# A change to a kernel

A Trainium2 kernel in raw Bass. Each change is traced through the code before it is run; then its result is given, and at the end why.

## The inputs

From the reference program:

~~~python
D_MODEL = 1024
BATCH = 1
SEQ = 1024
DEPTH = 2
GRID_W = 64
CTX_LEN = 256
N_MOD = 6
EPS = 1e-6
ROPE_BASE = 10000.0
QBLK = 128
NEG_INF = -1e30
A_HEADS = 12
A_NOPE = 64
A_ROPE = 32
A_QK = A_NOPE + A_ROPE
A_V = 64
A_Q_LORA = 256
A_KV_LORA = 128
A_IN = A_Q_LORA + A_KV_LORA + A_ROPE
B_GROUPS = 4
B_GDIM = 64
B_WIDTH = B_GROUPS * B_GDIM
EVEN_IN = A_IN + B_WIDTH
EVEN_MIX = A_HEADS * A_V + B_WIDTH
C_HEADS = 12
C_KV_HEADS = 4
C_GROUP = C_HEADS // C_KV_HEADS
C_HDIM = 64
C_WINDOW = 128
C_QW = C_HEADS * C_HDIM
C_KW = C_KV_HEADS * C_HDIM
D_GROUPS = 4
D_GDIM = 64
D_WIDTH = D_GROUPS * D_GDIM
D_WINDOWS = (2, 4, 8, 16)
ODD_IN = C_QW + 2 * C_KW + D_WIDTH
ODD_MIX = C_QW + D_WIDTH
D_FF = 2816
CONV_W = 3
N_EVEN = (DEPTH + 1) // 2
N_ODD = DEPTH // 2
kernel_name = 'hybrid_mla_fnet_swa_pool_dit'
_drawn_inputs = setup_inputs
def setup_inputs(seed: int = 0) -> dict:
    key = jax.random.key(seed)
    ks = iter(jax.random.split(key, 32))
    D = D_MODEL
    def nrm(shape, scale):
        return jax.random.normal(next(ks), shape, jnp.float32) * scale
    def gain(shape):
        return 1.0 + nrm(shape, 0.02)
    return {
        'x': nrm((BATCH, SEQ, D), 1.0),
        'c': nrm((BATCH, D), 1.0),
        'ctx': nrm((BATCH, CTX_LEN, D), 1.0),
        'c_ctx': nrm((D,), 1.0),
        'mod_w': nrm((DEPTH, D, N_MOD * D), 0.5 * D ** -0.5),
        'mod_b': nrm((DEPTH, N_MOD * D), 0.01),
        'norm1_g': gain((DEPTH, D)),
        'norm2_g': gain((DEPTH, D)),
        'mla_w_in': nrm((N_EVEN, D, EVEN_IN), D ** -0.5),
        'mla_cq_g': gain((N_EVEN, A_Q_LORA)),
        'mla_ckv_g': gain((N_EVEN, A_KV_LORA)),
        'mla_w_uq': nrm((N_EVEN, A_Q_LORA, A_HEADS * A_QK), A_Q_LORA ** -0.5),
        'mla_w_ukv': nrm((N_EVEN, A_KV_LORA, A_HEADS * (A_NOPE + A_V)), A_KV_LORA ** -0.5),
        'mla_q_g': gain((N_EVEN, A_QK)),
        'mla_k_g': gain((N_EVEN, A_QK)),
        'fnet_w': nrm((N_EVEN, B_GROUPS, B_GDIM, B_GDIM), B_GDIM ** -0.5),
        'even_w_out': nrm((N_EVEN, EVEN_MIX, D), EVEN_MIX ** -0.5),
        'win_w_in': nrm((N_ODD, D, ODD_IN), D ** -0.5),
        'win_q_g': gain((N_ODD, C_HDIM)),
        'win_k_g': gain((N_ODD, C_HDIM)),
        'win_sink': nrm((N_ODD, C_KV_HEADS, C_GROUP), 0.5),
        'pool_w': nrm((N_ODD, D_GROUPS, D_GDIM, D_GDIM), D_GDIM ** -0.5),
        'pool_scale': 0.5 + nrm((N_ODD, D_WIDTH), 0.1),
        'odd_w_out': nrm((N_ODD, ODD_MIX, D), ODD_MIX ** -0.5),
        'ffn_up': nrm((DEPTH, D, 2 * D_FF), D ** -0.5),
        'ffn_conv_w': nrm((DEPTH, CONV_W, 2 * D_FF), CONV_W ** -0.5),
        'ffn_conv_b': nrm((DEPTH, 2 * D_FF), 0.01),
        'ffn_down': nrm((DEPTH, D_FF, D), D_FF ** -0.5),
    }
def setup_inputs(seed=0):
    import zlib
    import numpy as np
    out = dict(_drawn_inputs(seed))
    spreads = {}
    factors = {'ctx': 3.727,
     'mod_b': 4.363,
     'norm1_g': 8.0,
     'norm2_g': 6.51,
     'mla_cq_g': 8.0,
     'mla_ckv_g': 8.0,
     'mla_q_g': 8.0,
     'mla_k_g': 8.0,
     'win_q_g': 8.0,
     'win_k_g': 8.0,
     'win_sink': 8.0,
     'pool_scale': 4.642,
     'ffn_conv_b': 8.0}
    for name, (base, spread) in spreads.items():
        noise = np.random.default_rng([zlib.crc32(name.encode()), seed]).standard_normal(out[name].shape)
        drawn = base * np.exp(spread * noise) if base else spread * noise
        out[name] = __import__('jax').numpy.asarray(drawn.astype(out[name].dtype))
    for name, factor in factors.items():
        out[name] = (out[name] * factor).astype(out[name].dtype)
    return out
~~~

## The kernel

This version passes the check below. Parts that the changes do not touch are left out, as marked.

~~~python
from contextlib import ExitStack, contextmanager
from itertools import count
import numpy as np
import concourse.bass as bass
from concourse import mybir
F32 = mybir.dt.float32
BF16 = mybir.dt.bfloat16
F32R = mybir.dt.float32r
ALU = mybir.AluOpType
ACT = mybir.ActivationFunctionType
AX_X = mybir.AxisListType.X
ds = bass.ds
P = 128
D = 1024
KT = D // P
SEQ, CTX = 1024, 256
T = SEQ + CTX
GRID_W = 64
DEPTH = 2
N_MOD = 6
EPS = 1e-6
BANK = 512
CH = [(0, 512), (512, 1024), (1024, 1280)]
# ... lines 24 to 28 left out
C_GROUP = C_HEADS // C_KV
# ... lines 30 to 34 left out
N_CONST = 10 * P
(W_MODB, W_NG, W_CQG, W_CKVG, W_G0, W_G1, W_SINK, W_PS, W_FN, W_PW) = np.cumsum(
    [0, 192, 4 * KT * 2, 2, 1, 2, 2, 12, 2, 256]).tolist()
N_SMALL = W_PW + 256
def constants():
# ... lines 40 to 61 left out
    def rope(dim):
        n = dim // 4
        inv = np.float32(10000.0) ** (-np.arange(n, dtype=np.float32) / np.float32(n))
        row, col = (t // GRID_W).astype(np.float32), (t % GRID_W).astype(np.float32)
# ... lines 66 to 90 left out
def program(nc, a, out):
    ctx = ExitStack()
    with ctx:
        def sb(name, shape, dt=F32):
            return ctx.enter_context(nc.sbuf_tensor(name, shape, dt))
        held = []
        def sem(name):
            held.append(nc.alloc_semaphore(name))
            return held[-1]
# ... lines 100 to 103 left out
        X = sb("X", [P, KT, T])
        cst = sb("cst", [P, N_CONST])
        sml = sb("sml", [P, N_SMALL])
        mod = sb("mod", [P, DEPTH * N_MOD * KT, 2])
        gsc = sb("gsc", [P, DEPTH * 2 * KT, 2])
# ... lines 109 to 113 left out
        PS = ctx.enter_context(nc.psum_tensor("PS", [P, 8 * BANK], F32))
        BASE = -(-nc.sbuf_base // 32) * 32
        ARENA = (nc.sbuf_usable_end - BASE) // 4
        parts = count()
        O_ACC = ARENA - T
        O_SQ = ARENA - 4 * T
        def big(off, *shape):
            assert off + int(np.prod(shape)) <= ARENA, (off, shape, ARENA)
            t = nc.alloc_sbuf_tensor_at(f"part{next(parts)}", [P, *shape], F32, offset=BASE + 4 * off, align_bytes=4)
            return t[(slice(None),) * (1 + len(shape))]
        def place(name, off, *shape):
            assert off + int(np.prod(shape)) <= ARENA, (name, off, ARENA)
            return nc.alloc_sbuf_tensor_at(name, [P, *shape], F32R, offset=BASE + 4 * off)
        def ps(bank, n, rows=slice(0, P)):
            return PS[rows, bank * BANK:bank * BANK + n]
        ident = cst[:, C_IDENT:C_IDENT + P]
        ones = cst[:, C_ONES:C_ONES + P]
# ... lines 131 to 210 stand in the diff
                    dve.wait_ge(s["cst"], 32)
                    dve.tensor_copy(identb[:, :], ident).then_inc(s["dve"], 1)
                    for n, col in enumerate((C_GE, C_LE)):
                        dve.tensor_copy(maskb[:, n, :], cst[:, col:col + P]).then_inc(s["dve"], 1)
                    for n in range(2):
                        dve.tensor_scalar(rot0[:, n, :], cst[0:A_QK, C_R0:C_R0 + A_QK],
# ... lines 217 to 242 stand in the diff
                halves = uh, ul
                def square(act, k):
                    if k == 0:
                        act.preload_act_table_set("natural_log_exp_and_others")
                    if k >= 3:
# ... lines 248 to 259 stand in the diff
                            op = act.activation(uh[:, k, lo:hi], tt[k % 2][:, lo:hi], ACT.Identity,
                                                bias=moda(layer, 3 * which, k, v))
                        op.then_inc(s["uh"], 1)
                def pe(pe):
                    pe.wait_ge(s["sum"], KT - 1)
                    for c0, c1 in chunks:
                        mm = pe.matmul(PS[:, c0:c1], ones, acc[:, c0:c1], start=True, stop=True)
                    mm.then_inc(s["acc"], 1)
                def add(dve, k):
                    dve.wait_ge(s["sq"], k + 1)
                    if k >= 2:
                        dve.wait_ge(s["sum"], k - 1)
                    dve.tensor_tensor(acc[:, :n], acc[:, :n], sq[k % 2][:, :n], ALU.add).then_inc(s["sum"], 1)
                def dve_apply(dve):
                    dve.wait_ge(s["rinv"], 1)
                    def rest(k):
                        dve.wait_ge(s["uh"], k + 1)
                        for lo, hi, v in streams:
                            op = dve.scalar_tensor_tensor(
                                out=ul[:, k, lo:hi], in0=tt[k % 2][:, lo:hi], scalar=moda(layer, 3 * which, k, v),
                                in1=uh[:, k, lo:hi].bitcast(F32), op0=ALU.add, op1=ALU.subtract)
                        op.then_inc(s["ul"], 1)
                    for k in range(KT):
                        if k >= 2:
                            dve.wait_ge(s["ul"], k - 1)
                        for lo, hi, v in streams:
                            g = gsc[:, (2 * layer + which) * KT + k, v:v + 1]
                            op = dve.scalar_tensor_tensor(out=tt[k % 2][:, lo:hi], in0=X[:, k, lo:hi], scalar=g,
                                                          in1=lnb[:, lo:hi], op0=ALU.mult, op1=ALU.mult)
                        op.then_inc(s["t"], 1)
                        if k:
                            rest(k - 1)
                    rest(KT - 1)
            return parts
        def linear(tag, w, rhs, tiles, tokens, woff, take, source=None, norm=None, after=None, reload=False):
            rh, rl = rhs
# ... lines 296 to 302 left out
            W = [big(woff + b * D, KT, P) for b in range(2)]
            Wh = [place(tag + f"wh{b}", woff + (2 + b) * D, KT, P) for b in range(2)]
            Wl = [place(tag + f"wl{b}", woff + (4 + b) * D, KT, P) for b in range(2)]
            with ExitStack() as c2:
                s = {n: sem(tag + n) for n in
# ... lines 308 to 310 left out
                def _(sp):
                    def load(i, b):
                        sp.dma_start(W[b], w[ds(2 * i + b, 1)].rearrange("o p (k n) -> (o p) k n", k=KT))\
                            .then_inc(s[f"w{b}"], 16)
                    load(0, 0)
                    load(0, 1)
                    if reload:
                        sp.dma_start(X[:, :, :], a["xT"]).then_inc(s["x"], 16)
                    if tiles > 2:
                        with sp.Fori(1, tiles // 2) as i:
                            for b in range(2):
                                sp.wait_ge(s[f"low{b}"], i)
                                load(i, b)
                @block.scalar
                def _(act):
                    def high(b, i):
                        act.wait_ge(s[f"w{b}"], 16 * i + 16)
                        act.wait_ge(s[f"mm{b}"], i)
# ... lines 329 to 335 stand in the diff
                    def square(m):
                        if after and m >= 0:
                            act.wait_ge(s[f"taken{m % 2}"], m // 2 + 1)
                            after.square(act, m)
                    with each(act, tiles // 2 - 1) as trips:
                        for i in trips:
                            high(1, i)
                            square(2 * i - 1 if after else -1)
                            high(0, i + 1)
                            square(2 * i if after else -1)
                    high(1, tiles // 2 - 1)
# ... lines 347 to 349 left out
                def _(pe):
                    if norm:
                        norm.pe(pe)
                    ready = norm.sems["ul"] if norm else s["srcl"]
                    with pe.Fori(0, tiles // 2) as i:
                        for b in range(2):
                            chunks = [c for c in CH if c[0] < tokens[b]]
                            pe.wait_ge(s[f"low{b}"], i + 1)
                            pe.wait_ge(s[f"taken{b}"], i)
# ... lines 359 to 367 left out
                def _(dve):
                    def low(b, i):
                        dve.wait_ge(s[f"high{b}"], i + 1)
                        dve.tensor_tensor(Wl[b][:, :, :], W[b], Wh[b][:, :, :].bitcast(F32), ALU.subtract)\
                            .then_inc(s[f"low{b}"], 1)
                    def store(b, i):
                        dve.wait_ge(s[f"mm{b}"], i + 1)
                        take(dve, 2 * i + b, PS[:, 3 * b * BANK:3 * b * BANK + tokens[b]])\
                            .then_inc(s[f"taken{b}"], 1)
# ... lines 377 to 386 left out
                    def add(m):
# ... lines 388 to 404 left out
            def take(dve, m, y):
                for lo, hi, v in [x for x in STREAMS if x[0] < tokens]:
                    xs = X[:, ds(m, 1), lo:hi].rearrange("p o n -> p (o n)")
                    op = dve.scalar_tensor_tensor(out=xs, in0=y[:, lo:hi], scalar=moda(layer, which, m, v), in1=xs,
                                                  op0=ALU.mult, op1=ALU.add)
                return op
# ... lines 411 to 415 left out
        def ffn(layer, n, norm, after=None, stored=None):
# ... lines 417 to 420 left out
            with ExitStack() as c2:
# ... lines 422 to 427 left out
                uh, ul = norm.halves
                gh = buf(2, n, name="gh")
                gl = buf(2, n, name="gl")
                W = [buf(KT, P) for b in range(2)]
                Wh = [buf(KT, P, name=f"Wh{b}") for b in range(2)]
                Wl = [buf(KT, P, name=f"Wl{b}") for b in range(2)]
# ... lines 434 to 461 left out
                def _(sp):
                    def load(g, place):
                        t_, kind = PLACES[place % 4]
                        g = g + place // 4
                        at_least(sp, "lo", 4 * g + place % 4 - 1)
                        sp.dma_start(W[place % 2][:, :, :], a["w_up"][layer][ds(kind * FT + 2 * g + t_, 1)]
                                     .rearrange("o p (k n) -> (o p) k n", k=KT)).then_inc(s[f"w{place % 2}"], 16)
# ... lines 469 to 476 left out
                    sp.dma_start(cw[:, :, :], a["conv"][layer].rearrange("p (k n) -> p k n", n=4)).then_inc(s["cw"], 16)
                    load(0, 0)
                    def leave():
                        for r, (m, c) in enumerate(by_tile if stored else []):
                            lo, hi = chunks[c]
                            sp.wait_ge(s["acc"], NO * (NG - 1) + r + 1)
                            sp.dma_start(out[:, m, lo:hi], X[:, m, lo:hi]).then_inc(stored, 16)
                        if stored:
                            sp.wait_ge(stored, 16 * NO)
                    groups(sp, group, leave)
                @block.tensor
                def _(pe):
# ... lines 489 to 493 left out
                    def up(g, place):
# ... lines 495 to 499 left out
                        for k in range(KT):
                            if isinstance(g, int) and q == 0:
                                pe.wait_ge(norm.sems["ul"], k + 1)
# ... lines 503 to 525 left out
                def _(act):
                    def high(g, place):
                        g, place = g + place // 4, place % 4
                        q = 4 * g + place
                        act.wait_ge(s[f"w{place % 2}"], 16 * (2 * g + place // 2 + 1))
                        at_least(act, "up", q - 1)
                        act.activation(Wh[place % 2][:, :, :], W[place % 2][:, :, :], ACT.Copy).then_inc(s["hi"], 1)
# ... lines 533 to 540 left out
                    def silu(g, t_):
                        act.wait_ge(s["conv"], 4 * g + 2 * t_ + 1)
                        at_least(act, "mul", 2 * g + t_)
                        act.activation(sg[:, :], cg[:, :], ACT.Silu).then_inc(s["silu"], 1)
                    def gated_high(g, t_):
                        act.wait_ge(s["mul"], 2 * g + t_ + 1)
                        at_least(act, "y", NO * g)
                        act.activation(gh[:, t_, :], gp[:, :], ACT.Copy).then_inc(s["gh"], 1)
                    def down_high(g):
                        act.wait_ge(s["wd"], 16 * (g + 1))
                        at_least(act, "y", NO * g)
                        act.activation(WDh[:, :, :], WD[:, :, :], ACT.Copy).then_inc(s["dhi"], 1)
                    def group(g, before, after):
                        high(g, 1)
                        centre(g, 0)
                        silu(g, 0)
                        high(g, 2)
                        centre(g, 1)
                        gated_high(g, 0)
                        high(g, 3)
                        down_high(g)
                        centre(g, 2)
                        silu(g, 1)
                        if after:
                            high(g, 4)
# ... lines 566 to 572 stand in the diff
                        for m in range(KT if after else 0):
                            act.wait_ge(s["acc"], NO * (NG - 1) + len(chunks) * (m + 1))
                            after.square(act, m)
                    groups(act, group, squares)
                @block.vector
                def _(dve):
                    def low(g, place):
                        g, place = g + place // 4, place % 4
                        dve.wait_ge(s["hi"], 4 * g + place + 1)
                        dve.tensor_tensor(Wl[place % 2][:, :, :], W[place % 2][:, :, :],
                                          Wh[place % 2][:, :, :].bitcast(F32), ALU.subtract).then_inc(s["lo"], 1)
                    def sides(g, place):
# ... lines 585 to 594 left out
                        op.then_inc(s["left"], 1)
                        dve.wait_ge(s["left"], q + 1)
# ... lines 597 to 601 left out
                    def product(g, t_):
                        dve.wait_ge(s["conv"], 4 * g + 2 * t_ + 2)
                        dve.wait_ge(s["silu"], 2 * g + t_ + 1)
                        at_least(dve, "gl", 2 * g + t_)
                        dve.tensor_tensor(gp[:, :], sg[:, :], cv[:, :], ALU.mult).then_inc(s["mul"], 1)
                        dve.wait_ge(s["gh"], 2 * g + t_ + 1)
                        dve.tensor_tensor(gl[:, t_, :], gp[:, :], gh[:, t_, :].bitcast(F32), ALU.subtract)\
                            .then_inc(s["gl"], 1)
# ... lines 610 to 613 left out
                    def add(g, outs=by_width, after=None):
                        at_least(dve, "acc", NO * g)
                        for r, (m, c) in enumerate(outs):
                            lo, hi = chunks[c]
                            dve.wait_ge(s["y"], NO * g + r + 1)
                            dve.scalar_tensor_tensor(out=X[:, m, lo:hi], in0=ps(DNB[r % 2], hi - lo),
                                                     scalar=moda(layer, 5, m, 0 if lo < SEQ else 1), in1=X[:, m, lo:hi],
                                                     op0=ALU.mult, op1=ALU.add).then_inc(s["acc"], 1)
# ... lines 622 to 625 left out
                    def group(g, before, after):
                        low(g, 1)
                        if before:
                            add(g - 1)
                        sides(g, 0)
                        low(g, 2)
                        sides(g, 1)
                        product(g, 0)
                        low(g, 3)
                        down_low(g)
                        sides(g, 2)
                        if after:
                            low(g, 4)
                        sides(g, 3)
                        product(g, 1)
                    low(0, 0)
                    norm.dve_apply(dve)
                    dve.wait_ge(s["cw"], 16)
                    groups(dve, group, lambda: add(NG - 1, by_tile, after))
        O_MIX = KT * T
# ... lines 646 to 653 stand in the diff
        def copy_take(dst, tokens):
            def take(dve, m, y):
                return dve.tensor_copy(dst[:, ds(m, 1), :tokens].rearrange("p o n -> p (o n)"), y)
            return take
        V0 = U[:, :, :].rearrange("p k n -> p (k n)")[:, 0:10 * A_HEADS * 64]\
            .rearrange("p (t h d) -> p t h d", t=10, h=A_HEADS)
        def latents_and_fourier():
            HALF = SEQ // 2
            o = O_A
            def take(*shape):
                nonlocal o
                v = big(o, *shape)
                o += int(np.prod(shape))
                return v
            sq = take(2, T)
            lnb = take(T)
# ... lines 670 to 683 left out
            with ExitStack() as c2:
                s = {n: sem("lf_" + n) for n in
# ... lines 686 to 689 left out
                def _(sp):
                    sp.dma_start(DF, a["dft"]).then_inc(s["df"], 16)
                    sp.dma_start(ALT[0:1, :], a["alt"]).then_inc(s["df"], 16)
                    sp.dma_start(wv, a["w_v0"]).then_inc(s["w"], 16)
                    sp.dma_start(DC, a["dftc"].rearrange("t p s n -> p t s n")).then_inc(s["dc"], 16)
                @block.gpsimd
                def _(pool):
                    pool.memset(O[:, :, 0:1], 0.0).then_inc(s["zero"], 1)
                @block.scalar
                def _(act):
                    act.preload_act_table_set("natural_log_exp_and_others")
                    n = 0
                    for i, (tiles, width, _) in enumerate(parts):
                        for t_ in tiles:
                            if n >= 2:
                                act.wait_ge(s["acc"], n - 1)
                            act.activation(sq[:, n % 2, :], H[:, t_, :], ACT.Square).then_inc(s["sq"], 1)
                            n += 1
                        act.wait_ge(s["acc"], n)
# ... lines 709 to 716 left out
                    for p in range(2):
                        act.activation(SBS[:, p, :], ps(2 + p, HALF), ACT.Copy).then_inc(s["sbc"], 1)
# ... lines 719 to 725 left out
                def _(pe):
# ... lines 727 to 732 left out
                    for i, (tiles, _, _) in enumerate(parts):
                        for t_ in tiles:
                            pe.wait_ge(s["sq"], n + 1)
# ... lines 736 to 738 left out
                            mm.then_inc(s["acc"], 1)
# ... lines 740 to 742 left out
                    pe.wait_ge(s["zero"], 1)
# ... lines 744 to 835 left out
        def heads0():
            o = O_A
            def take(*shape):
                nonlocal o
                v = big(o, *shape)
                o += int(np.prod(shape))
                return v
# ... lines 843 to 847 left out
            acc = [Xf[:, n * T:(n + 1) * T] for n in range(2)]
            pr = [Xf[:, 2 * T + n * 2 * BANK:2 * T + (n + 1) * 2 * BANK] for n in range(3)]
            raw = [take(BANK) for _ in range(2)]
            sq = [take(BANK) for _ in range(2)]
# ... lines 852 to 854 left out
            lnb = take(BANK)
# ... lines 856 to 872 left out
            with ExitStack() as c2:
# ... lines 874 to 892 left out
                def _(sp):
                    sp.dma_start(rope[0:A_QK], a["rope0"]).then_inc(s["tab"], 16)
                    def load(p, b):
                        sp.dma_start(wq[b], a["wqk0"][ds(p, 1)].rearrange("o p n -> (o p) n")).then_inc(s[f"w{b}"], 16)
# ... lines 897 to 904 left out
                def _(pool):
# ... lines 906 to 920 left out
                    def add(h, u):
# ... lines 922 to 1080 left out
                def _(act):
# ... lines 1082 to 1089 left out
                            act.activation(sk[0:64, lo:hi], ps(PB[w], n, slice(0, 64)), ACT.Square).then_inc(s["sq"], 1)
# ... lines 1091 to 1152 left out
                    act.activation(sk[64:96, :], H[0:32, 3, :], ACT.Copy).then_inc(s["kr"], 1)
                    act.wait_ge(s["krm"], 1)
                    act.wait_ge(s["krt"], 1)
                    act.activation(sk[64:96, :], H[0:32, 3, :], ACT.Square).then_inc(s["krs"], 1)
# ... lines 1157 to 1168 left out
                def _(dve):
                    def finish(h, tile, half):
                        dve.wait_ge(s["rs"], h + 1)
                        for n, (lo, w) in enumerate(((0, BANK), (BANK, BANK), (SEQ, P), (SEQ + P, P))):
                            rows_, at = slice(64 * (n % 2), 64 * (n % 2) + 64), BANK * (n // 2)
# ... lines 1174 to 1178 left out
                    def unit(p, b, w):
# ... lines 1180 to 1189 left out
                        if w == 5:
                            dve.wait_ge(s["rinv"], 6 * p + w + 1)
                            dve.scalar_tensor_tensor(out=qa[b][0:96, lo:hi], in0=x, scalar=g, in1=norm_,
                                                     op0=ALU.mult, op1=ALU.mult).then_inc(s["out"], 1)
                            return
                        v = 2 * p + w - 3
                        dve.wait_ge(s["sq"], 6 * p + w + 1)
# ... lines 1197 to 1202 left out
                        dve.tensor_tensor(T_, T_, rope[0:96, 1, lo:hi], ALU.mult).then_inc(s["ts"], 1)
                        dve.wait_ge(s["ts"], v + 1)
                        dve.tensor_tensor(t1[0:96, :n], t1[0:96, :n], T_, ALU.add).then_inc(s["ta"], 1)
                        dve.wait_ge(s["ta"], v + 1)
                        dve.wait_ge(s["rinv"], 6 * p + w + 1)
                        dve.tensor_tensor(qa[b][0:96, lo:hi], t1[0:96, :n], norm_, ALU.mult).then_inc(s["out"], 1)
                    def step(kind, n, p, b):
# ... lines 1210 to 1218 left out
                        if kind == "row":
# ... lines 1220 to 1223 left out
                            dve.tensor_scalar(mcb[:, 8:10], mc[:, 24:26], -1.0, None, ALU.mult).then_inc(s["mn"], 1)
                    dve.wait_ge(s["tab"], 16)
                    dve.wait_ge(s["kr"], 1)
                    dve.scalar_tensor_tensor(out=kx[64:96, :], in0=sk[64:96, :], scalar=sml[64:96, W_G0 + 1:W_G0 + 2],
                                             in1=rope[64:96, 0, :], op0=ALU.mult, op1=ALU.mult).then_inc(s["krt"], 1)
                    dve.wait_ge(s["krm"], 1)
                    T_ = PS[64:96, RB * BANK:RB * BANK + T]
                    dve.tensor_tensor(T_, T_, rope[64:96, 1, :], ALU.mult).then_inc(s["krp"], 1)
                    dve.wait_ge(s["krt"], 1)
                    dve.wait_ge(s["krp"], 1)
                    dve.tensor_tensor(kx[64:96, :], kx[64:96, :], T_, ALU.add).then_inc(s["krc"], 1)
                    dve.wait_ge(s["krc"], 1)
                    def steps(p, b):
                        for u in range(NU):
                            for one in steps_of(u):
                                step(*one, p, b)
                    steps(0, 0)
                    steps(1, 1)
                    with dve.Fori(0, 5) as i:
                        finish(2 * i, i, 0)
                        steps(2 * i + 2, 0)
                        finish(2 * i + 1, i, 1)
# ... lines 1246 to 1252 stand in the diff
        halves = place("mix0h", 0, KT, T), place("mix0l", O_H, KT, T)
        norm0 = ffn_norm(0, T)
        linear("out0_", a["w_out0"], halves, KT, (T, T), O_H + KT * T, residual(0, 2, T), source=MIX,
               after=norm0, reload=True)
        O_QK1 = 2 * KT * T
        O_V1 = O_QK1 + KT * T
        O_Z = O_V1 + 10 * C_KV * 64
        PAD = 8
        ZW = SEQ + 2 * PAD
        O_B = O_Z + 2 * ZW
        u1h, u1l = place("u1h", 0, KT, T), place("u1l", KT * T, KT, T)
        norm10 = split_norm("n1_", 1, 0, T, u1h, u1l, big(O_QK1, T), big(O_QK1 + T, T))
        ffn(0, T, norm0, after=norm10)
        recycle()
        MIX1 = big(0, KT, SEQ)
        QK1 = big(O_QK1, KT, T)
        V1 = big(O_V1, 10, C_KV, 64)
        Z = big(O_Z, 2, ZW)
        def pool_take(dve, m, y):
            return dve.tensor_copy(Z[:, ds(m, 1), PAD:PAD + SEQ].rearrange("p o n -> p (o n)"), y)
        def values_and_pooling():
# ... lines 1274 to 1278 left out
            with ExitStack() as c2:
                s = {n: sem("v1_" + n) for n in
# ... lines 1281 to 1283 left out
                def _(sp):
                    sp.dma_start(wv, a["w_v1"]).then_inc(s["w"], 16)
                    sp.dma_start(inv, a["pool_inv"].rearrange("p t (q n) -> p (t q) n", n=CTX)).then_inc(s["inv"], 16)
                @block.scalar
                def _(act):
                    act.wait_ge(s["w"], 16)
                    act.activation(wvh[:, :, :], wv, ACT.Copy).then_inc(s["wh"], 1)
                    for t_ in range(10):
                        act.wait_ge(s["v"], t_ + 1)
                        act.activation(V1[:, t_, :, :], ps(t_ % 2, 256).rearrange("p (h d) -> p h d", h=C_KV),
                                       ACT.Copy).then_inc(s["vc"], 1)
# ... lines 1295 to 1312 left out
                def _(dve):
                    dve.wait_ge(s["wh"], 1)
                    dve.tensor_tensor(wvl[:, :, :], wv, wvh[:, :, :].bitcast(F32), ALU.subtract).then_inc(s["wl"], 1)
# ... lines 1316 to 1341 left out
                    for t_ in range(2):
                        dve.wait_ge(s["mm"], t_ + 1)
                        dve.tensor_scalar(MIX1[:, 6 + t_, :], PS[:, (4 + 2 * t_) * BANK:(6 + 2 * t_) * BANK],
                                          sml[:, W_PS + t_:W_PS + t_ + 1], None, ALU.mult).then_inc(s["out"], 1)
        def heads1():
            free = [[KT * SEQ, O_QK1], [O_Z, ARENA]]
            def take(*shape):
                n = int(np.prod(shape))
                part = next(f for f in free if f[1] - f[0] >= n)
                part[0] += n
                return big(part[0] - n, *shape)
# ... lines 1353 to 1356 left out
            acc = [take(SEQ) for _ in range(2)]
# ... lines 1358 to 1361 left out
            sq = [take(BANK) for _ in range(2)]
# ... lines 1363 to 1366 left out
            t1, lnb = X[:, 0:2, SEQ:T], X[:, 2:4, SEQ:T]
# ... lines 1368 to 1379 left out
            def at(pair, side, kind, *what):
# ... lines 1381 to 1401 left out
            with ExitStack() as c2:
# ... lines 1403 to 1420 left out
                def _(pool):
# ... lines 1422 to 1442 left out
                    def add(n, u):
# ... lines 1444 to 1464 left out
                def _(pe):
# ... lines 1466 to 1482 left out
                    def value(n, u, unit, c, lo, hi, stop):
                        G, _ = head(n)
# ... lines 1485 to 1538 left out
                    def rows(G, jj):
                        R = C_GROUP * G + jj
                        pe.wait_ge(s["mn"], R + 1)
                        at_least(pe, "mr", R)
                        for m in range(8):
                            mm = pe.matmul(ps(RB + m // 4, BANK, slice(64, 65))[:, (m % 4) * P:(m % 4 + 1) * P],
                                           mcb[:, 8 * jj + m:8 * jj + m + 1], identb[:, :], start=True, stop=True)
                        mm.then_inc(s["mrow"], 1)
                        done["row"] += 1
# ... lines 1548 to 1574 left out
                def _(act):
# ... lines 1576 to 1593 left out
                    def row(G, jj):
# ... lines 1595 to 1625 left out
                    def end(n):
# ... lines 1627 to 1649 left out
                def _(dve):
# ... lines 1651 to 1660 left out
                    def turn(G, w):
                        t_, c = prods[w]
                        lo, hi = CH[c]
                        m = hi - lo
                        at_least(dve, "out", NW * G + w)
                        dve.scalar_tensor_tensor(out=halved(t1, m), in0=in_halves(QK1[:, 2 * G + t_, lo:hi]),
                                                 scalar=sml[:, W_G1 + 1 - t_:W_G1 + 2 - t_],
                                                 in1=in_halves(rope[:, 0, lo:hi]), op0=ALU.mult, op1=ALU.mult)\
                            .then_inc(s["t1"], 1)
# ... lines 1670 to 1731 left out
        linear("pool_", a["w_pool"], (u1h, u1l), 2, (SEQ, SEQ), O_B, pool_take,
               norm=norm10)
# ... lines 1734 to 1743 left out
def kernel(**inputs):
# ... lines 1745 to 1747 left out
    def cols(v):
        return v.reshape(-1, P).T
    def rows(m):
        return m.reshape(-1, P, m.shape[-1]).transpose(1, 0, 2)
# ... lines 1752 to 1759 left out
    small = np.zeros((P, N_SMALL), np.float32)
# ... lines 1761 to 1763 left out
    for layer in range(DEPTH):
# ... lines 1765 to 1782 left out
    z["w_in0"] = tiles(np.concatenate([w[:, :416], pad, w[:, 416:]], 1))
# ... lines 1784 to 1813 left out
~~~

## The check

Each version is built for the chip and then run in the instruction-level simulator with its race detector on. The run must end, and the outputs must be finite and agree with the reference within bounds. A version can fail by a data race, a semaphore race, a deadlock, NaN or inf, wrong values, a read of memory that it has not written, or a refusal by the build. The simulator fills memory that was never written with NaN and refuses most reads of bytes that still belong to an earlier tile.

## Change 1, to the kernel above

~~~diff
--- before.py
+++ after.py
@@ -131,80 +131,163 @@
         bones = cst[:, C_BONES:C_BONES + P]
         def moda(layer, which, tile, s, n=1):
             return mod[:, ds((layer * N_MOD + which) * KT + tile, n), s]
-        def mods(norm):
-            GROUPS, GW, NBUF = DEPTH * N_MOD * D // (4 * BANK), 4 * BANK, 6
+        def input_and_mods(norm, rhs, take):
+            GROUPS, GW, RING = DEPTH * N_MOD * D // (4 * BANK), 4 * BANK, 4
+            TILES = 6
+            LATER = (GROUPS - 1) * KT
+            rh, rl = rhs
+            W0 = [big(O_H + b * GW, GW) for b in range(3)] + [big(O_MIX + b * GW, GW) for b in range(5)]
+            at = O_A + 2 * T
+            W = [big(at + b * D, KT, P) for b in range(2)]
+            Wh = [place(f"in0_wh{b}", at + (2 + b) * D, KT, P) for b in range(2)]
+            Wl = [place(f"in0_wl{b}", at + (4 + b) * D, KT, P) for b in range(2)]
+            at += 6 * D
+            R = [big(at, GW), big(at + GW, GW), big(O_H + 6 * T - GW, GW), big(at + 2 * GW, GW)]
+            at += 3 * GW
+            assert at == FIRST_END
+            sil = big(at, KT, 32)
+            cT = big(at + 32 * KT, KT, 2)
+            row = big(at + 34 * KT, BANK)
+            MB, CB = 6, 7
             with ExitStack() as c2:
-                def tensor(name, shape, dt=F32):
-                    return c2.enter_context(nc.sbuf_tensor("mod_" + name, shape, dt))
-                cT = tensor("cT", [P, KT, 2])
-                sil = tensor("silu", [P, KT, 32])
-                row = [tensor(f"row{b}", [P, BANK]) for b in range(2)]
-                W = [tensor(f"w{b}", [P, GW]) for b in range(NBUF)]
-                s = {n: sem("mod_" + n) for n in
-                     ("in", "cst", "zero", "sil", "dve", "used", "rowc", "cols", "out")
-                     + tuple(f"x{q}" for q in range(4)) + tuple(f"w{b}" for b in range(NBUF))}
+                s = {n: sem("in0_" + n) for n in
+                     ("in", "cst", "zero", "sil", "dve", "gsc", "used", "first", "rowc", "cols", "out")
+                     + tuple(f"x{q}" for q in range(4)) + tuple(f"r{b}" for b in range(RING))
+                     + tuple(f"{n}{b}" for n in ("w", "high", "low", "mm", "taken") for b in range(2))}
                 block = c2.enter_context(nc.Block())
                 @block.sync
                 def _(sp):
-                    sp.dma_start(cT[:, :, :], a["cT"]).then_inc(s["in"], 16)
-                    def load(i):
-                        if i >= NBUF:
-                            sp.wait_ge(s["used"], i - NBUF + 1)
-                        sp.dma_start(W[i % NBUF][:, :], a["mod_w"][i]).then_inc(s[f"w{i % NBUF}"], 16)
+                    def weights(m):
+                        if m >= 2:
+                            sp.wait_ge(s[f"low{m % 2}"], m // 2)
+                        sp.dma_start(W[m % 2], a["w_in0"][m].rearrange("p (k n) -> p k n", k=KT))\
+                            .then_inc(s[f"w{m % 2}"], 16)
+                    def later(i):
+                        if i == 0:
+                            sp.wait_ge(norm.sems["sum"], KT - 1)
+                        if i == 2:
+                            sp.wait_ge(s["used"], KT)
+                        if i == 3:
+                            sp.wait_ge(norm.sems["ul"], KT)
+                        if i >= RING:
+                            sp.wait_ge(s["used"], KT + i - RING + 1)
+                        sp.dma_start(R[i % RING], a["mod_w"][KT + i]).then_inc(s[f"r{i % RING}"], 16)
+                    sp.dma_start(cT, a["cT"]).then_inc(s["in"], 16)
                     for q in range(4):
                         sp.dma_start(X[:, 2 * q:2 * q + 2, :], a["xT"][:, 2 * q:2 * q + 2, :]).then_inc(s[f"x{q}"], 16)
-                    load(0)
-                    sp.dma_start(sml[:, :], a["small"]).then_inc(s["cst"], 16)
                     sp.dma_start(cst[:, :], a["const"]).then_inc(s["cst"], 16)
-                    for i in range(1, GROUPS * KT):
-                        load(i)
+                    for k in range(KT):
+                        sp.dma_start(W0[k], a["mod_w"][k]).then_inc(s["first"], 16)
+                        if k == 0:
+                            sp.dma_start(sml[:, :], a["small"]).then_inc(s["cst"], 16)
+                    weights(0)
+                    weights(1)
+                    for i in range(LATER):
+                        if i in (5, 8, 14, 22):
+                            weights((5, 8, 14, 22).index(i) + 2)
+                        later(i)
                 @block.gpsimd
                 def _(pool):
-                    pool.memset(sil[:, :, :], 0.0).then_inc(s["zero"], 1)
+                    pool.memset(sil, 0.0).then_inc(s["zero"], 1)
                 @block.scalar
                 def _(act):
+                    def high(m):
+                        act.wait_ge(s[f"w{m % 2}"], 16 * (m // 2 + 1))
+                        if m >= 2:
+                            act.wait_ge(s[f"mm{m % 2}"], m // 2)
+                        act.activation(Wh[m % 2][:, :, :], W[m % 2], ACT.Copy).then_inc(s[f"high{m % 2}"], 1)
+                    def rows(g):
+                        act.wait_ge(s["used"], KT * (g + 1))
+                        if g:
+                            act.wait_ge(s["cols"], g)
+                        act.activation(row, ps(MB, BANK), ACT.Copy).then_inc(s["rowc"], 1)
                     act.wait_ge(s["in"], 16)
                     act.wait_ge(s["zero"], 1)
-                    act.activation(sil[:, :, 0:2], cT[:, :, :], ACT.Silu).then_inc(s["sil"], 1)
+                    act.activation(sil[:, :, 0:2], cT, ACT.Silu).then_inc(s["sil"], 1)
                     for k in range(KT):
                         if k % 2 == 0:
                             act.wait_ge(s[f"x{k // 2}"], 16)
                         norm.square(act, k)
-                    for g in range(GROUPS):
-                        act.wait_ge(s["used"], KT * (g + 1))
-                        if g >= 2:
-                            act.wait_ge(s["cols"], g - 1)
-                        act.activation(row[g % 2][:, :], ps(g % 2, BANK), ACT.Copy).then_inc(s["rowc"], 1)
+                    norm.act_inverse(act)
+                    rows(0)
+                    high(0)
+                    norm.act_halves(act)
+                    high(1)
+                    for m in range(2, TILES):
+                        rows(m - 1)
+                        high(m)
+                    rows(GROUPS - 1)
                 @block.tensor
                 def _(pe):
-                    pe.wait_ge(s["sil"], 1)
-                    def product(g):
-                        if g >= 2:
-                            pe.wait_ge(s["rowc"], g - 1)
-                        for k in range(KT):
-                            i = KT * g + k
-                            pe.wait_ge(s[f"w{i % NBUF}"], 16 * (i // NBUF + 1))
-                            for j in range(4):
-                                mm = pe.matmul(ps(g % 2, BANK, slice(32 * j, 32 * j + 32)), sil[:, k, :],
-                                               W[i % NBUF][:, j * BANK:(j + 1) * BANK],
-                                               start=(k == 0), stop=(k == KT - 1))
-                            mm.then_inc(s["used"], 1)
+                    def part(g, k, w):
+                        for j in range(4):
+                            mm = pe.matmul(ps(MB, BANK, slice(32 * j, 32 * j + 32)), sil[:, k, :],
+                                           w[:, j * BANK:(j + 1) * BANK], start=(k == 0), stop=(k == KT - 1))
+                        mm.then_inc(s["used"], 1)
                     def turn(g):
                         pe.wait_ge(s["rowc"], g + 1)
-                        if g >= 2:
-                            pe.wait_ge(s["out"], g - 1)
+                        if g:
+                            pe.wait_ge(s["out"], g)
                         for q in range(4):
-                            mm = pe.matmul(ps(4 + g % 2, 32)[:, 8 * q:8 * q + 8], row[g % 2][:, q * P:(q + 1) * P],
+                            mm = pe.matmul(ps(CB, 32)[:, 8 * q:8 * q + 8], row[:, q * P:(q + 1) * P],
                                            cst[:, C_SEL + 64:C_SEL + 72], start=True, stop=True)
                         mm.then_inc(s["cols"], 1)
-                    product(0)
+                    pe.wait_ge(s["sil"], 1)
                     pe.wait_ge(s["cst"], 32)
-                    for g in range(1, GROUPS):
-                        product(g)
-                        turn(g - 1)
-                    turn(GROUPS - 1)
+                    for k in range(KT):
+                        if k == KT - 1:
+                            norm.pe(pe)
+                        pe.wait_ge(s["first"], 16 * (k + 1))
+                        part(0, k, W0[k])
+                    turn(0)
+                    for m in range(TILES):
+                        b = m % 2
+                        pe.wait_ge(s[f"low{b}"], m // 2 + 1)
+                        if m >= 2:
+                            pe.wait_ge(s[f"taken{b}"], m // 2)
+                        for k in range(KT):
+                            if m == 0:
+                                pe.wait_ge(norm.sems["ul"], k + 1)
+                            for p_, (left, right) in enumerate(((Wh, rh), (Wh, rl), (Wl, rh))):
+                                for n, (lo, hi) in enumerate(CH):
+                                    mm = pe.matmul(ps(3 * b + n, hi - lo), left[b][:, k, :], right[:, k, lo:hi],
+                                                   start=(k == 0 and p_ == 0), stop=(k == KT - 1 and p_ == 2))
+                            if k == KT - 1:
+                                mm.then_inc(s[f"mm{b}"], 1)
+                            if k == 2 and m:
+                                turn(m)
+                            i = KT * m + k
+                            if i < LATER:
+                                if k == 0:
+                                    pe.wait_ge(s["rowc"], m + 1)
+                                pe.wait_ge(s[f"r{i % RING}"], 16 * (i // RING + 1))
+                                part(m + 1, k, R[i % RING])
                 @block.vector
                 def _(dve):
+                    def low(m):
+                        b = m % 2
+                        dve.wait_ge(s[f"high{b}"], m // 2 + 1)
+                        dve.tensor_tensor(Wl[b][:, :, :], W[b], Wh[b][:, :, :].bitcast(F32), ALU.subtract)\
+                            .then_inc(s[f"low{b}"], 1)
+                    def store(m):
+                        b = m % 2
+                        dve.wait_ge(s[f"mm{b}"], m // 2 + 1)
+                        take(dve, m, PS[:, 3 * b * BANK:3 * b * BANK + T]).then_inc(s[f"taken{b}"], 1)
+                    def vectors(g):
+                        dve.wait_ge(s["cols"], g + 1)
+                        modb = sml[:, W_MODB + 32 * g:W_MODB + 32 * (g + 1)]
+                        dve.tensor_tensor(mod[:, 16 * g:16 * g + 16, :].rearrange("p (j q) v -> p j q v", j=4),
+                                          ps(CB, 32).rearrange("p (q j v) -> p j q v", q=4, j=4),
+                                          modb.rearrange("p (j q v) -> p j q v", j=4, q=4), ALU.add)\
+                            .then_inc(s["out"], 1)
+                        n = {0: 0, 2: 1, 3: 2, 5: 3}.get(g)
+                        if n is not None:
+                            o = (n // 2 * N_MOD + 1 + 3 * (n % 2)) * KT
+                            gain = sml[:, W_NG + n * 2 * KT:W_NG + (n + 1) * 2 * KT].rearrange("p (x y) -> p x y", y=2)
+                            dve.wait_ge(s["out"], g + 1)
+                            dve.scalar_tensor_tensor(out=gsc[:, n * KT:(n + 1) * KT, :], in0=mod[:, o:o + KT, :],
+                                                     scalar=1.0, in1=gain, op0=ALU.add, op1=ALU.mult)\
+                                .then_inc(s["gsc"], 1)
                     dve.memset(eps[:, :], EPS).then_inc(s["dve"], 1)
                     for k in range(1, KT):
                         norm.add(dve, k)
@@ -217,26 +300,23 @@
                                           sml[0:A_QK, W_G0 + n:W_G0 + n + 1], None, ALU.mult).then_inc(s["dve"], 1)
                         dve.tensor_scalar(rot1[:, n, :], cst[:, C_R1:C_R1 + P],
                                           sml[:, W_G1 + n:W_G1 + n + 1], None, ALU.mult).then_inc(s["dve"], 1)
-                    for g in range(GROUPS):
-                        dve.wait_ge(s["cols"], g + 1)
-                        modb = sml[:, W_MODB + 32 * g:W_MODB + 32 * (g + 1)]
-                        dve.tensor_tensor(mod[:, 16 * g:16 * g + 16, :].rearrange("p (j q) v -> p j q v", j=4),
-                                          ps(4 + g % 2, 32).rearrange("p (q j v) -> p j q v", q=4, j=4),
-                                          modb.rearrange("p (j q v) -> p j q v", j=4, q=4), ALU.add)\
-                            .then_inc(s["out"], 1)
-                    dve.wait_ge(s["out"], GROUPS)
-                    for n in range(2 * DEPTH):
-                        layer, which = n // 2, 1 + 3 * (n % 2)
-                        o = (layer * N_MOD + which) * KT
-                        g = sml[:, W_NG + n * 2 * KT:W_NG + (n + 1) * 2 * KT].rearrange("p (x y) -> p x y", y=2)
-                        dve.scalar_tensor_tensor(out=gsc[:, n * KT:(n + 1) * KT, :], in0=mod[:, o:o + KT, :],
-                                                 scalar=1.0, in1=g, op0=ALU.add, op1=ALU.mult).then_inc(s["dve"], 1)
-        def split_norm(tag, layer, which, n, uh, ul, lnb, tt1):
+                    vectors(0)
+                    dve.wait_ge(s["gsc"], 1)
+                    low(0)
+                    norm.dve_apply(dve)
+                    low(1)
+                    for m in range(TILES):
+                        store(m)
+                        if m + 2 < TILES:
+                            low(m + 2)
+                        if m:
+                            vectors(m)
+        def split_norm(tag, layer, which, n, uh, ul, lnb, tt1, end=ARENA):
             chunks = [c for c in CH if c[0] < n]
             streams = [x for x in STREAMS if x[0] < n]
             s = {n_: nc.alloc_semaphore(tag + n_) for n_ in ("sq", "sum", "acc", "ln", "rinv", "t", "uh", "ul")}
-            acc = big(O_ACC, T)
-            sq = [big(O_SQ + b * T, T) for b in range(2)]
+            acc = big(end - T, T)
+            sq = [big(end - (4 - b) * T, T) for b in range(2)]
             tt = [acc, tt1]
             class parts:
                 sems = s
@@ -248,12 +328,13 @@
                         act.wait_ge(s["sum"], k - 2)
                     act.activation((acc if k == 0 else sq[k % 2])[:, :n], X[:, k, 0:n], ACT.Square)\
                         .then_inc(s["sq"], 1)
-                def act_apply(act):
+                def act_inverse(act):
                     act.wait_ge(s["acc"], 1)
                     act.activation(lnb[:, :n], PS[:, 0:n], ACT.Ln, bias=eps[:, 0:1], scale=1.0 / D)\
                         .then_inc(s["ln"], 1)
                     act.wait_ge(s["ln"], 1)
                     act.activation(lnb[:, :n], lnb[:, :n], ACT.Exp, scale=-0.5).then_inc(s["rinv"], 1)
+                def act_halves(act):
                     for k in range(KT):
                         act.wait_ge(s["t"], k + 1)
                         for lo, hi, v in streams:
@@ -329,7 +410,8 @@
                         act.activation(Wh[b][:, :, :], W[b], ACT.Copy).then_inc(s[f"high{b}"], 1)
                     high(0, 0)
                     if norm:
-                        norm.act_apply(act)
+                        norm.act_inverse(act)
+                        norm.act_halves(act)
                     if source is not None:
                         for k in range(KT):
                             act.activation(rh[:, k, :], source[:, k, :], ACT.Copy).then_inc(s["srch"], 1)
@@ -566,7 +648,8 @@
                         centre(g, 3)
                         gated_high(g, 1)
                     high(0, 0)
-                    norm.act_apply(act)
+                    norm.act_inverse(act)
+                    norm.act_halves(act)
                     act.preload_act_table_set("silu_and_others")
                     act.wait_ge(s["cw"], 16)
                     def squares():
@@ -646,8 +729,8 @@
         O_H = O_MIX + KT * T
         O_A = O_H + 6 * T
         u0 = place("u0h", 0, KT, T), place("u0l", O_MIX, KT, T)
-        norm00 = split_norm("n0_", 0, 0, T, *u0, big(O_A, T), big(O_A + T, T))
-        mods(norm00)
+        FIRST_END = O_A + 2 * T + 6 * D + 3 * 4 * BANK
+        norm00 = split_norm("n0_", 0, 0, T, *u0, big(O_A, T), big(O_A + T, T), FIRST_END)
         U = big(0, KT, T)
         MIX = big(O_MIX, KT, T)
         H = big(O_H, 6, T)
@@ -1246,7 +1329,7 @@
                         steps(2 * i + 3, 1)
                     finish(10, 5, 0)
                     finish(LAST, 5, 1)
-        linear("in0_", a["w_in0"], u0, 6, (T, T), O_A + 2 * T, copy_take(H, T), norm=norm00)
+        input_and_mods(norm00, u0, copy_take(H, T))
         latents_and_fourier()
         heads0()
         recycle()
~~~

### Trace

1. Hunks in order.
- `mods` becomes `input_and_mods`. It covers the modulation products, the first norm and the `in0_` projection. It has buffers `W0` (8), `R` (4), `W/Wh/Wl`, `sil`, `cT`, one `row`; banks 0-5 for the projection, 6 (`MB`) and 7 (`CB`); new semaphores `first`, `r0..r3`, `gsc`, and the w/high/low/mm/taken pairs.
- DVE: the group loop becomes `vectors(g)`, and `gsc` is computed per group.
- `split_norm` gains `end`; `act_apply` splits into `act_inverse` and `act_halves`.
- `linear` and `ffn` call both parts.
- `FIRST_END` is defined and passed to `norm00`; the `linear("in0_"...)` call is replaced.

2. Addresses in fp32 words. T=1280, so O_MIX=10240, O_H=20480, O_A=28160. W/Wh/Wl take 30720..36864. R0 is 36864..38912, R1 38912..40960, R2 26112..28160, R3 40960..43008. FIRST_END = 28160+2560+6144+6144 = 43008, so `assert at == FIRST_END` holds. `sil` is 43008..43264, `cT` ends at 43280, `row` ends at 43792, which is 175168 bytes.

3. Does that fit? With all 224 KiB usable, 229376 bytes. The named tensors are X 40960, cst 5120, sml 789*4=3156, mod 768, gsc 256, and about 2564 for rot0, rot1, identb, maskb and eps by their use. The remainder is about 176552, leaving roughly 1.4 KB. With 16 KiB reserved it would not fit, but the untouched `linear("pool_"...)` already needs O_B+6D = 35360+6144 = 41504 words (166016 bytes), more than 212992-50260 = 162732. So that reservation is not in force. The declarations are in left-out lines; the sum appears to fit, narrowly.

4. Norm buffers with `end`=43008: acc 41728..43008, sq0 37888..39168, sq1 39168..40448, lnb 28160..29440, tt1 29440..30720. R0 and R1 overlay the squares. `later(0)` waits `norm.sems["sum"]` at 7, the last add, so both squares have been consumed. R3 overlays acc, which is also tt[0]; `later(3)` waits `ul` at 8, after `rest(7)`. Both close.

5. W0[3..7] is 10240..20480, exactly `u0l`. Can `dve_apply` write it too early? `vectors(0)` waits `cols` 1, from `turn(0)`, which waits `rowc` 1, which waits `used` 8. All eight W0 buffers have been read by then. W0[2] (24576..26624) overlaps R2; `later(2)` waits `used` 8. Closed.

6. R2 also overlaps H[4] (25600..26880) and H[5]. The last R2 load is i=38, read by PE at m=4, k=6. `store(4)` waits `mm0` at 3, set by the k=7 projection matmul of m=4, issued after that read. The Trainium skill's TensorE page says matmuls start and complete in program order, so the write of H[4] follows the read.

7. PSUM. Norm sums use banks 0-2; the `Ln` reading them completes before `high(0)`, then `low(0)`, then m=0's matmuls. The b=1 projection uses 3-5. Bank 6: `part(m+1,0)` waits `rowc` m+1, so `rows(m)` has read it. Bank 7: `turn(g)` waits `out` g. `row` is rewritten only after `cols` g. Closed.

8. Deadlock by hand. First trip: PE m=0 needs `low0` 1 and `ul` k+1, neither of which needs m=0; R3 needs `ul` 8, which DVE and ACT reach alone. Middle, m=2: `low0` 2 needs `high(2)`, with weights(2) issued before later(5) and `rows(1)` satisfied by `used` 16. `turn(2)` needs `out` 2: `vectors(1)` follows `low(3)`, which needs `rows(2)` (`used` 24, reached in m=1), `mm1` 1 and weights(3) before later(8). weights(4) at i=14 waits `low0` 2, needing only parts through i=7 and m=0; weights(5) at i=22 waits `low1` 2, needing parts through i=15. Last, m=5: `turn(5)` needs `rowc` 6 (`used` 48, finished in m=4) and `out` 5 from `vectors(4)`. No cycle appears.

9. Gains: group g fills mod columns 16g..16g+15. n=0 reads 8..15 (g=0), n=1 reads 32..39 (g=2), n=2 reads 56..63 (g=3), n=3 reads 80..87 (g=5). The map {0:0, 2:1, 3:2, 5:3} matches, and `dve.wait_ge(s["out"], g + 1)` stands before each read.

10. Ring semaphores: `later(i)` for i>=4 waits `used` KT+i-3, meaning part i-4 finished, which itself waited for that slot's previous DMA. One DMA per `r` semaphore is in flight. `w0` and `w1` are likewise held by `low`. `cst` carries two DMAs but is waited only at the total of 32.

11. `first` is different. SP runs
`for k in range(KT): sp.dma_start(W0[k], a["mod_w"][k]).then_inc(s["first"], 16)`
with no wait between the eight issues. PE runs `pe.wait_ge(s["first"], 16 * (k + 1))` and then `part(0, k, W0[k])` for every k. Can the wait for 32 be met without W0[1] having landed? Each DMA adds its 16 in pieces from up to 16 SDMA engines that finish independently. If the DMA for W0[0] has contributed its 16, the DMA for W0[1] has contributed 15 and W0[2]'s early engines have contributed 1, the semaphore reads 32. Then `part(0, 1, W0[1])` reads partitions not yet written. The same holds for k=2..6; k=7, waiting at the total of 128, is safe.

12. Does same-queue issue order rescue this? The Trainium skill's DMA page says completion is not FIFO per issuing engine, and warns of exactly this: two in-flight DMAs sharing a semaphore let a wait at an intermediate multiple of 16 pass early, so each in-flight slot needs its own semaphore. `pe.wait_ge(s["cst"], 32)` orders the const and small loads, and none of W0[1..7], which SP issues after them. `norm.pe(pe)` at k=7 comes after seven reads. Nothing else covers W0[1..6]. The replaced code gave each buffer its own `w{b}`, refilled only after `used`. This suspicion does not close.

13. Weighing. Placement, PSUM reuse and the wait chains hold; space is narrow but appears to fit. The ambiguous waits on `first` at 32..112 come early in the kernel and exist on every schedule, since different DMA increments can satisfy them. The data race on W0 is their consequence. The forecast is that the detector reports the semaphore `in0_first` as a semaphore race.

Verdict before the run: it fails with a semaphore race (chance of passing: 12 in 100).

### Result

The version failed with a semaphore race.

~~~text
SemaphoreRace: PE (I-284) waits for semaphore $115 in0_first >= 32, which can be met by SP (I-91) (incremented it to 32) and also by SP (I-97) (incremented it to 128): on hardware the wait may pass after either.
~~~

## Trying a fix

Step 11 found this. PE's `pe.wait_ge(s["first"], 16 * (k + 1))` at k=1 is the wait for 32 on `in0_first`; the increments of SP's I-91 (to 32) and I-97 (to 128) can both meet it. Each of the eight `W0[k]` loads needs a semaphore of its own, as the `r` ring has.

~~~diff
--- before.py
+++ after.py
@@ -152,5 +152,6 @@
             with ExitStack() as c2:
                 s = {n: sem("in0_" + n) for n in
-                     ("in", "cst", "zero", "sil", "dve", "gsc", "used", "first", "rowc", "cols", "out")
+                     ("in", "cst", "zero", "sil", "dve", "gsc", "used", "rowc", "cols", "out")
+                     + tuple(f"first{k}" for k in range(KT))
                      + tuple(f"x{q}" for q in range(4)) + tuple(f"r{b}" for b in range(RING))
                      + tuple(f"{n}{b}" for n in ("w", "high", "low", "mm", "taken") for b in range(2))}
@@ -178,5 +179,5 @@
                     sp.dma_start(cst[:, :], a["const"]).then_inc(s["cst"], 16)
                     for k in range(KT):
-                        sp.dma_start(W0[k], a["mod_w"][k]).then_inc(s["first"], 16)
+                        sp.dma_start(W0[k], a["mod_w"][k]).then_inc(s[f"first{k}"], 16)
                         if k == 0:
                             sp.dma_start(sml[:, :], a["small"]).then_inc(s["cst"], 16)
@@ -238,5 +239,5 @@
                         if k == KT - 1:
                             norm.pe(pe)
-                        pe.wait_ge(s["first"], 16 * (k + 1))
+                        pe.wait_ge(s[f"first{k}"], 16)
                         part(0, k, W0[k])
                     turn(0)
~~~

Each `first{k}` is raised by one DMA only, so its wait for 16 can be met only by the full load of `W0[k]`. The patch takes seven more semaphores; from number 115 for `in0_first` that likely stays below 256, though later lists are partly left out. The other printed DMA waits have one load in flight or wait for the total. A fault in placement or waits hidden behind this one remains possible, but none shows in the trace. Chance of passing: 86 in 100.

The patched version passed the check.

The pass confirms that the patched version meets the check; it was not run on a chip. The patch cures the fault and keeps all eight loads in flight, with no added wait. It gives up seven more semaphores, and the estimate that they fit rested partly on left-out lines. The try says that each load "needs a semaphore of its own"; one wait for the total of 128 before the first `part` would also be sound, but it would delay the first products until every load had landed.

## Why change 1 failed

The deciding rule is in the Trainium skill's DMA page: a DMA's increment arrives in pieces from engines that finish independently, so an intermediate total does not show which load landed. Before the change, each of the six buffers had its own `w{b}`, and a refill waited on `used`.

On a chip, pieces of later loads can fill the count while part of `W0[k]` is stale, and `part(0, k, W0[k])` would then multiply wrong weights. The same page reports such stale reads, measured on trn2 in another program.

The trace in hindsight. The forecast was right, and steps 11 and 12 decided it. Step 3 rested partly on declarations in left-out lines (about 2564 bytes inferred from use). The patched version keeps the same placement and wait chains apart from the waits on the first loads. Its pass settles, for the build and the simulator, that the buffers of step 3 fit and that the chains of step 8 do not deadlock; it does not confirm the margin that step 3 computed. No second fault showed.

To carry over. When a change preloads several buffers with unwaited DMAs and consumes them one at a time, check that each load in flight has its own semaphore; a shared one is sound where a wait counts every load, or where each increment that it does not count is ordered after the wait or after the increments that it counts.
